# A change to a kernel

A Trainium2 kernel in Tile. Each change is traced through the code before it is run; then its result is given, and at the end why.

## The inputs

From the reference program:

~~~python
D_MODEL = 1024
BATCH = 1
SEQ = 512
DEPTH = 2
HALF = D_MODEL // 2
HGRN_HEADS = 4
HGRN_DIM = HALF // HGRN_HEADS
HGRN_CHUNK = 64
FOX_HEADS = 8
FOX_DIM = HALF // FOX_HEADS
LRU_WIDTH = HALF
LRU_BLOCKS = 8
LRU_BLOCK_DIM = LRU_WIDTH // LRU_BLOCKS
LRU_C = 8.0
CONV_WIDTH = 4
SB_HEADS = 8
SB_DIM = HALF // SB_HEADS
Q_BLOCK = 128
D_FF = -(-8 * D_MODEL // (3 * 256)) * 256
N_EVEN = (DEPTH + 1) // 2
N_ODD = DEPTH // 2
ALPHA = (2 * DEPTH) ** 0.25
BETA = (8 * DEPTH) ** -0.25
EVEN_IN = 7 * HALF + FOX_HEADS
ODD_IN = 2 * LRU_WIDTH + 3 * HALF
EPS = 1e-5
kernel_name = 'hybrid_hgrn2_fox_rglru_stickbreaking'
_drawn_inputs = setup_inputs
def setup_inputs(seed: int = 0) -> dict:
    key = jax.random.key(seed)
    ks = jax.random.split(key, 24)
    f32 = jnp.float32
    nrm = lambda k, shp, s: jax.random.normal(k, shp, f32) * s
    x = jax.random.normal(ks[0], (BATCH, SEQ, D_MODEL), f32)
    ev_w_in = nrm(ks[1], (N_EVEN, D_MODEL, EVEN_IN), D_MODEL ** -0.5)
    ev_fox_bf = 1.0 + nrm(ks[2], (N_EVEN, FOX_HEADS), 0.1)
    hgrn_lb = nrm(ks[3], (DEPTH + 1, HALF), 0.1)
    ev_hgrn_norm_g = 1.0 + nrm(ks[4], (N_EVEN, HGRN_DIM), 0.02)
    ev_w_out = nrm(ks[5], (N_EVEN, D_MODEL, D_MODEL), BETA * D_MODEL ** -0.5)
    od_w_in = nrm(ks[6], (N_ODD, D_MODEL, ODD_IN), D_MODEL ** -0.5)
    od_conv_w = nrm(ks[7], (N_ODD, CONV_WIDTH, LRU_WIDTH), CONV_WIDTH ** -0.5)
    od_conv_b = nrm(ks[8], (N_ODD, LRU_WIDTH), 0.02)
    od_gate_a_w = nrm(ks[9], (N_ODD, LRU_BLOCKS, LRU_BLOCK_DIM, LRU_BLOCK_DIM), LRU_BLOCK_DIM ** -0.5)
    od_gate_a_b = nrm(ks[10], (N_ODD, LRU_WIDTH), 0.02)
    od_gate_x_w = nrm(ks[11], (N_ODD, LRU_BLOCKS, LRU_BLOCK_DIM, LRU_BLOCK_DIM), LRU_BLOCK_DIM ** -0.5)
    od_gate_x_b = nrm(ks[12], (N_ODD, LRU_WIDTH), 0.02)
    a_c = jax.random.uniform(ks[13], (N_ODD, LRU_WIDTH), f32, 0.9, 0.999) ** (1.0 / LRU_C)
    od_lru_lambda = jnp.log(a_c) - jnp.log1p(-a_c)
    od_w_out = nrm(ks[14], (N_ODD, D_MODEL, D_MODEL), BETA * D_MODEL ** -0.5)
    ffn_w13 = nrm(ks[15], (DEPTH, D_MODEL, 2 * D_FF), D_MODEL ** -0.5)
    ffn_w2 = nrm(ks[16], (DEPTH, D_FF, D_MODEL), BETA * D_FF ** -0.5)
    ln_g = 1.0 + nrm(ks[17], (DEPTH, 2, D_MODEL), 0.02)
    ln_b = nrm(ks[18], (DEPTH, 2, D_MODEL), 0.02)
    return {'x': x, 'ev_w_in': ev_w_in, 'ev_fox_bf': ev_fox_bf, 'hgrn_lb': hgrn_lb,
            'ev_hgrn_norm_g': ev_hgrn_norm_g, 'ev_w_out': ev_w_out, 'od_w_in': od_w_in,
            'od_conv_w': od_conv_w, 'od_conv_b': od_conv_b, 'od_gate_a_w': od_gate_a_w,
            'od_gate_a_b': od_gate_a_b, 'od_gate_x_w': od_gate_x_w, 'od_gate_x_b': od_gate_x_b,
            'od_lru_lambda': od_lru_lambda, 'od_w_out': od_w_out, 'ffn_w13': ffn_w13,
            'ffn_w2': ffn_w2, 'ln_g': ln_g, 'ln_b': ln_b}
def setup_inputs(seed=0):
    import zlib
    import numpy as np
    out = dict(_drawn_inputs(seed))
    spreads = {}
    factors = {'ev_fox_bf': 64.0,
     'hgrn_lb': 6.913,
     'ev_hgrn_norm_g': 28.056,
     'od_conv_b': 3.891,
     'od_gate_a_b': 64.0,
     'od_gate_x_b': 64.0}
    for name, (base, spread) in spreads.items():
        noise = np.random.default_rng([zlib.crc32(name.encode()), seed]).standard_normal(out[name].shape)
        drawn = base * np.exp(spread * noise) if base else spread * noise
        out[name] = __import__('jax').numpy.asarray(drawn.astype(out[name].dtype))
    for name, factor in factors.items():
        out[name] = (out[name] * factor).astype(out[name].dtype)
    return out
~~~

## The kernel

This version passes the check below.

~~~python
from contextlib import ExitStack
import concourse.bass as bass
import concourse.tile as tile
from concourse import mybir
from concourse._compat import with_exitstack
F32 = mybir.dt.float32
F32R = mybir.dt.float32r
BF16 = mybir.dt.bfloat16
U8 = mybir.dt.uint8
AF = mybir.ActivationFunctionType
ALU = mybir.AluOpType
AX = mybir.AxisListType
P = 128
T = 512
D = 1024
NTB = T // P
NKB = D // P
NFB = 22
EPS = 1e-5
EXP_MAX = 41.0
ALPHA = 4.0 ** 0.25
LEVELS = (64, 32, 16, 8, 4, 2, 1)
C_LB = 0
C_NG = 12
C_BF = 13
C_LOSEL = 14
C_CW = 16
C_CB = 32
C_BA = 36
C_BX = 40
C_LAM = 44
NPP = 48
S_IA, S_FA, S_QA, S_GA, S_VB, S_QB, S_KB, S_WO0 = 0, 4, 8, 12, 16, 20, 24, 28
S_FFN0 = 36
FFN_CHUNKS = 2 * NFB + NFB
S_XR = S_FFN0 + FFN_CHUNKS
S_GR, S_QD, S_KD, S_VD, S_WO1 = S_XR + 4, S_XR + 8, S_XR + 12, S_XR + 16, S_XR + 20
S_FFN1 = S_XR + 28
NCHUNK = S_FFN1 + FFN_CHUNKS
BANKS = {"g": 2, "s": 2, "sc": 1, "ho": 1, "pt": 1, "po": 1}
EARLY = (S_IA, S_IA + 1, S_IA + 2, S_IA + 3)
W2_PARTS = (((0, 8), (8, 16), (16, 18), (18, 22)), ((0, 8), (8, 16), (16, 22)))
H2 = T // 2
class Trunk:
    def __init__(self, tc, ctx, ins, out):
        self.tc, self.nc, self.out = tc, tc.nc, out
        self.ins = ins
        self.cp = ctx.enter_context(tc.tile_pool(name="cp", bufs=1))
        tile_ = lambda n, shape, dt=F32: setattr(self, n, self.cp.tile(shape, dt, name=n))
        tile_("par", [P, NPP])
        tile_("fill", [P, 320])
        for n in ("one", "eps", "nhalf"):
            tile_(n, [P, 1])
        for n in ("lb", "oml", "sp4"):
            tile_(n, [P, 4])
        tile_("ident", [P, P])
        for n in ("identb", "foxmask", "sbmask"):
            tile_(n, [P, P], BF16)
        self.sm = ctx.enter_context(tc.tile_pool(name="sm", bufs=1))
        self.bp = ctx.enter_context(tc.tile_pool(name="bp", bufs=1))
        self.sb = ctx.enter_context(tc.tile_pool(name="sb", bufs=1))
        self.ph = None
        self.pp = ctx.enter_context(tc.tile_pool(name="pp", bufs=1, space=bass.MemoryType.PSUM))
        self.n = 0
        self.hp = 1
    def nm(self, s):
        self.n += 1
        return f"{s}_{self.n}"
    def newest(self):
        return self.nc.cur_bb.bb.instructions[-1]
    def behind(self, ins, other):
        self.tc.add_manual_dep(ins, other.name, mybir.DependencyInfo(
            mybir.DependencyClass.NoSync, mybir.DependencyReason.DATA), reason="behind")
    def phase(self, name, **slots):
        self.slots = slots
        return self.tc.tile_pool(name=name, bufs=1)
    def t2k(self, s, shape=None, dt=F32, tag="t"):
        return self.ph.tile(shape or [P, T], dt, tag=tag, bufs=self.slots[tag], name=self.nm(s))
    def small(self, s, shape):
        return self.sm.tile(shape, F32, tag="sm", bufs=16, name=self.nm(s))
    def act(self, s):
        return self.sb.tile([P, T], F32R, tag="act", bufs=16, name=self.nm(s))
    def bank(self, tag, s="ps"):
        return self.pp.tile([P, T], F32, tag=tag, bufs=BANKS[tag], name=self.nm(s))
    def setup(self):
        nc, ins = self.nc, self.ins
        cp = self.cp
        nc.scalar.preload_act_table_set("natural_log_exp_and_others")
        bp = self.bp
        self.xh = bp.tile([P, NKB, T], F32R, name="xh")
        self.xl = bp.tile([P, NKB, T], F32R, name="xl")
        self.xt = bp.tile([P, NTB, D], F32, name="xt")
        self.start()
        nc.scalar.dma_start(self.par, ins["par"])
        nc.gpsimd.memset(self.one, 1.0)
        nc.gpsimd.memset(self.eps, EPS)
        nc.gpsimd.memset(self.nhalf, -0.5)
        self.setup_lb()
    def start(self):
        nc = self.nc
        warm = self.sb.tile([P, T], BF16, tag="gb", bufs=1, name="warm")
        nc.vector.memset(warm, 0.0)
        wp = self.bank("s", "warm")
        for _ in range(9):
            nc.tensor.matmul(wp, warm[:, 0:P], warm, start=True, stop=True)
        xs = self.xt.rearrange("p b (k t) -> p (b k) t", t=T)
        ws = []
        for idx in (S_FA, S_QA):
            ws.append((self.sb.tile([P, D], F32, tag="ws", bufs=2, name=self.nm("ws")),
                       self.sb.tile([P, D], F32R, tag="wh", bufs=5, name=self.nm("wh")),
                       self.sb.tile([P, D], F32R, tag="wl", bufs=5, name=self.nm("wl")), idx))
        third = [self.sb.tile([P, T], F32, tag="act", bufs=16, name=self.nm("ws")) for _ in range(2)]
        ws.append((None, self.sb.tile([P, D], F32R, tag="wh", bufs=5, name=self.nm("wh")),
                   self.sb.tile([P, D], F32R, tag="wl", bufs=5, name=self.nm("wl")), S_GA))
        cuts = (0, 1, 2, 4, 8)
        for n, (k0, k1) in enumerate(zip(cuts, cuts[1:])):
            c = slice(k0 * P, k1 * P)
            half = slice(k0 % 4 * P, (k1 - 1) % 4 * P + P)
            sts = [ws[0][0][:, c], ws[1][0][:, c], third[k0 // 4][:, half]]
            nc.sync.dma_start(xs[:, k0, :], self.ins["xT"][:, k0, :])
            for i, st in enumerate(sts):
                (nc.scalar if i and not n else nc.sync).dma_start(st, self.ins["wst"][ws[i][3]][:, c])
            for kb in range(k0 + 1, k1):
                nc.sync.dma_start(xs[:, kb, :], self.ins["xT"][:, kb, :])
            self.put(sts[0], ws[0][1][:, c], ws[0][2][:, c])
            self.put(xs[:, k0, :], self.xh[:, k0, :], self.xl[:, k0, :])
            for i in (1, 2):
                self.put(sts[i], ws[i][1][:, c], ws[i][2][:, c])
            for kb in range(k0 + 1, k1):
                self.put(xs[:, kb, :], self.xh[:, kb, :], self.xl[:, kb, :])
        self.first = [self.bank("ggs"[i], "pj") for i in range(3)]
        for kb in range(NKB):
            k = slice(kb * P, (kb + 1) * P)
            for (st, hi, lo, idx), ps in zip(ws, self.first):
                self.mm3(ps, hi[:, k], lo[:, k], self.xh[:, kb, :], self.xl[:, kb, :], kb == 0, kb == NKB - 1)
    def setup0(self):
        nc, ins, ph = self.nc, self.ins, self.ph
        self.c16 = ph.tile([16, T], F32R, name="c16")
        self.q2 = [ph.tile([P, T], F32R, name=f"q2{e}") for e in range(2)]
        self.k2 = [ph.tile([P, T], F32R, name=f"k2{e}") for e in range(2)]
        for e in range(2):
            o = slice(64 - 64 * e, P - 64 * e)
            nc.gpsimd.memset(self.q2[e][o].bitcast(F32), 0.0)
            nc.gpsimd.memset(self.q2[e][o.start:o.start + 2].bitcast(F32), 1.0)
            nc.gpsimd.memset(self.k2[e][o].bitcast(F32), 0.0)
        self.cmean = self.odd.tile([P, P], F32, name="cmean")
        nc.gpsimd.memset(self.cmean, 1.0 / P)
        self.ones = self.odd.tile([P, P], F32, name="ones")
        nc.gpsimd.memset(self.ones, 1.0)
    def constants(self):
        nc, ins, ph, cp = self.nc, self.ins, self.ph, self.cp
        cst = self.sb.tile([P, 3, P], F32, tag="gb", bufs=1, name="cst")
        nc.sync.dma_start(cst, ins["cst"])
        cp_ = nc.gpsimd.tensor_copy
        cp_(self.ident, cst[:, 0, :])
        cp_(self.identb, cst[:, 0, :])
        cp_(self.foxmask, cst[:, 1, :])
        cp_(self.sbmask, cst[:, 2, :])
        self.lvl = self.odd.tile([P, len(LEVELS), 64], U8, name="lvl")
        lst = self.t2k("lst", [P, len(LEVELS), 64], tag="E")
        nc.sync.dma_start(lst, ins["lvl"])
        nc.gpsimd.tensor_copy(self.lvl, lst)
    def setup_lb(self):
        nc, cp = self.nc, self.cp
        lbv = self.par[:, C_LB:C_LB + 12].rearrange("p (h r) -> p h r", r=3)
        mx = self.small("mx", [P, 4])
        nc.vector.tensor_reduce(mx, lbv, axis=AX.X, op=ALU.max)
        d = self.small("d", [P, 4, 3])
        nc.vector.tensor_tensor(d, lbv, mx.unsqueeze(2).to_broadcast([P, 4, 3]), ALU.subtract)
        e = self.small("e", [P, 4, 3])
        nc.scalar.activation(e, d, AF.Exp)
        s = self.small("s", [P, 4])
        nc.vector.tensor_reduce(s, e, axis=AX.X, op=ALU.add)
        r = self.small("r", [P, 4])
        nc.vector.reciprocal(r, s)
        nc.vector.tensor_tensor(self.lb, e[:, :, 0], r, ALU.mult)
        q = self.small("q", [P, 4])
        nc.vector.tensor_tensor(q, e[:, :, 1], e[:, :, 2], ALU.add)
        nc.vector.tensor_tensor(self.oml, q, r, ALU.mult)
    def weights_early(self, idx):
        nc = self.nc
        hi, lo = [self.sb.tile([P, D], F32R, tag=n, bufs=5, name=self.nm(n)) for n in ("wh", "wl")]
        for i in range(2):
            c = slice(i * T, (i + 1) * T)
            st = self.sb.tile([P, T], F32, tag="act", bufs=16, name=self.nm("ws"))
            nc.sync.dma_start(st, self.ins["wst"][idx][:, c])
            self.put(st, hi[:, c], lo[:, c])
        return hi, lo
    def weights(self, idx, ahead=False):
        nc = self.nc
        if idx in EARLY:
            return self.weights_early(idx)
        st = self.sb.tile([P, D], F32, tag="ws", bufs=2, name=self.nm("ws"))
        nc.sync.dma_start(st, self.ins["wst"][idx])
        self.wdma = self.newest()
        if ahead:
            hi, lo = [self.t2k(n, [P, D], F32R, n) for n in ("wah", "wal")]
        else:
            hi, lo = [self.sb.tile([P, D], F32R, tag=n, bufs=5, name=self.nm(n)) for n in ("wh", "wl")]
        with self.tc.high_priority(offset=self.hp):
            nc.scalar.copy(hi, st)
            nc.vector.tensor_tensor(lo, st,     hi.bitcast(F32), ALU.subtract)
        return hi, lo
    def put(self, dst, hi, lo):
        self.nc.scalar.copy(hi, dst)
        self.nc.vector.tensor_tensor(lo, dst, hi.bitcast(F32), ALU.subtract)
    def mm3(self, ps, ah, al, bh, bl, first, last, **kw):
        mm = self.nc.tensor.matmul
        mm(ps, ah, bh, start=first, stop=False, **kw)
        mm(ps, ah, bl, start=False, stop=False, **kw)
        mm(ps, al, bh, start=False, stop=last, **kw)
    def gemm_ws(self, w, ps, c0=0, c1=T):
        hi, lo = w
        for kb in range(NKB):
            k = slice(kb * P, (kb + 1) * P)
            self.mm3(ps[:, c0:c1], hi[:, k], lo[:, k], self.xh[:, kb, c0:c1], self.xl[:, kb, c0:c1],
                     kb == 0, kb == NKB - 1)
    def proj(self, idx):
        w = self.weights(idx)
        ps = self.bank("g", "pj")
        self.gemm_ws(w, ps)
        return ps
    def proj_halves(self, ws):
        pss = [self.bank("ggss"[i], "pj") for i in range(4)]
        for c in (0, 256):
            for w, ps in zip(ws, pss):
                self.gemm_ws(w, ps, c, c + 256)
        return pss
    def proj_tok(self, idx, sink):
        ws = [self.weights(idx + j) for j in range(4)]
        for tb in range(NTB):
            t = slice(tb * P, (tb + 1) * P)
            ps = self.bank("g", "pv")
            for kb in range(NKB):
                hi, lo = ws[kb // 2]
                c = slice((kb % 2) * T, (kb % 2) * T + T)
                self.mm3(ps, self.xh[:, kb, t], self.xl[:, kb, t], hi[:, c], lo[:, c], kb == 0, kb == NKB - 1)
            sink(tb, ps)
    def values(self, idx):
        v = [self.t2k("v", tag="v") for _ in range(NTB)]
        self.proj_tok(idx, lambda tb, ps: self.nc.scalar.copy(v[tb], ps))
        return v
    def ln_params(self, i):
        nc = self.nc
        gb = self.sb.tile([P, 2, D], F32, tag="gb", bufs=1, name=self.nm("gb"))
        for j in range(2):
            nc.sync.dma_start(gb[:, j, :], self.ins["lnp"][i, j:j + 1, :].to_broadcast([P, D]))
        return gb
    def ln(self, tb, gb, last, st):
        nc = self.nc
        y = self.xt[:, tb, :]
        mv = self.small("mv", [P, 2])
        nc.vector.bn_aggr(mv, st)
        ve = self.small("ve", [P, 1])
        nc.vector.tensor_scalar(ve, mv[:, 1:2], EPS, None, ALU.add)
        rs = self.small("rs", [P, 1])
        nc.gpsimd.tensor_tensor(rs, ve, self.nhalf, ALU.pow)
        for h in range(2):
            c = slice(h * T, (h + 1) * T)
            nc.vector.scalar_tensor_tensor(y[:, c], y[:, c], mv[:, 0:1], gb[:, 0, c], ALU.subtract, ALU.mult)
            nc.vector.scalar_tensor_tensor(y[:, c], y[:, c], rs, gb[:, 1, c], ALU.mult, ALU.add)
            self.lnlast = self.newest()
            if last:
                (nc.scalar if h else nc.sync).dma_start(self.out[tb * P:(tb + 1) * P, c], y[:, c])
                continue
            ps = self.bank(("pt", "po")[h], "tr")
            for j in range(4):
                nc.tensor.transpose(ps[:, j * P:(j + 1) * P], y[:, h * T + j * P:h * T + (j + 1) * P], self.ident)
            o = (slice(None), slice(4 * h, 4 * h + 4), slice(tb * P, (tb + 1) * P))
            pv = ps.rearrange("p (j t) -> p j t", t=P)
            nc.scalar.copy(self.xh[o], pv)
            nc.vector.tensor_tensor(self.xl[o], pv, self.xh[o].bitcast(F32), ALU.subtract)
    def add_res(self, tb, h, ps, first, op=ALU.add):
        y = self.xt[:, tb, h * T:(h + 1) * T]
        if first:
            self.nc.vector.scalar_tensor_tensor(y, y, ALPHA, ps, ALU.mult, op)
        else:
            self.nc.vector.tensor_tensor(y, y, ps, op)
    def out_rows(self, acts, base, lnidx=None, nxt=None, fin=False):
        n = len(acts)
        ws = [None, None]
        def piece(tb, h):
            t = slice(tb * P, (tb + 1) * P)
            ps = self.bank("g", "po")
            for kb, (ah, al) in enumerate(acts):
                hi, lo = ws[h][kb // 2]
                c = slice((kb % 2) * T, (kb % 2) * T + T)
                self.mm3(ps, ah[:, t], al[:, t], hi[:, c], lo[:, c], kb == 0, kb == n - 1)
            self.add_res(tb, h, ps, lnidx is None)
        def load(h):
            ws[h] = [self.weights(base + h * (n // 2) + j, fin and h * (n // 2) + j >= 4) for j in range(n // 2)]
        if lnidx is None:
            for h in range(2):
                load(h)
                for tb in range(NTB):
                    piece(tb, h)
            return
        load(0)
        load(1)
        gb = self.ln_params(lnidx)
        wa = []
        if nxt:
            wa += [self.weights(nxt + i, True) for i in range(2)]
        for tb in range(NTB):
            st = self.small("st", [P, 2, 6])
            for h in range(2):
                piece(tb, h)
                self.nc.vector.bn_stats(st[:, h, :], self.xt[:, tb, h * T:(h + 1) * T])
            self.ln(tb, gb, fin, st)
            if nxt and tb == 1:
                with self.tc.issue_after(self.lnlast):
                    wa += [self.weights(nxt + i, True) for i in range(2, 4)]
        return wa
    def out_stream(self, acts, base, first):
        n = len(acts)
        for h in range(2):
            pss = [self.bank((("g", "g", "s", "s"), ("sc", "ho", "pt", "po"))[h][i], "po") for i in range(NTB)]
            for j in range(n // 2):
                hi, lo = self.weights(base + h * (n // 2) + j)
                for i in range(2):
                    kb = 2 * j + i
                    ah, al = acts[kb]
                    c = slice(i * T, (i + 1) * T)
                    for tb in range(NTB):
                        t = slice(tb * P, (tb + 1) * P)
                        self.mm3(pss[tb], ah[:, t], al[:, t], hi[:, c], lo[:, c], kb == 0, kb == n - 1)
            for tb in range(NTB):
                self.add_res(tb, h, pss[tb], first)
    def fm(self, tag):
        if tag == "act":
            return self.sb.tile([P, 2, H2], F32R, tag="act", bufs=16, name=self.nm("fm"))
        return self.t2k("fm", [P, 2, H2], F32R, "fm")
    def put2(self, src):
        hi, lo = self.fm("act"), self.fm("fm")
        self.put(src, hi, lo)
        return hi, lo
    def forms(self, s):
        nc = self.nc
        q = s.rearrange("p a (h t) -> p (a h) t", t=H2)
        uv = self.put2(q[:, 0:4:2, :])
        d = self.t2k("d", [P, 2, H2], tag="d")
        nc.vector.tensor_tensor(d, q[:, 0:4:3, :], q[:, 1:2, :].to_broadcast([P, 2, H2]), ALU.subtract)
        dd = self.put2(d)
        v1 = self.fm("act")
        self.put(q[:, 3, :], v1[:, 0, :], v1[:, 1, :])
        nc.vector.scalar_tensor_tensor(q[:, 1, :], d[:, 0, :], -1.0, q[:, 3, :], ALU.mult, ALU.subtract)
        nc.vector.scalar_tensor_tensor(q[:, 0, :], q[:, 1, :], -1.0, q[:, 2, :], ALU.mult, ALU.subtract)
        ee = self.put2(q[:, 0:2, :])
        at = lambda p, i: (p[0][:, i, :], p[1][:, i, :])
        return {"u0": at(uv, 0), "v0": at(uv, 1), "u0-u1": at(dd, 0), "v1-u1": at(dd, 1),
                "s4": at(ee, 0), "s2": at(ee, 1), "v1": (v1[:, 0, :], v1[:, 1, :])}
    def products7(self, fs, base, first):
        nc = self.nc
        n = len(fs)
        seen = set()
        def load(dst, j, k, c, add=False):
            src = self.ins["wst"][base + (k - 1) * n + 2 * c + j - 1]
            if add:
                nc.gpsimd.dma_start(dst, src, accum_op=ALU.add)
            else:
                nc.sync.dma_start(dst, src)
        def split(st):
            hi, lo = [self.sb.tile([P, D], F32R, tag=t, bufs=5, name=self.nm(t)) for t in ("wh", "wl")]
            with self.tc.high_priority(offset=self.hp):
                self.put(st, hi, lo)
            return hi, lo
        def held(tag, j):
            ts = [self.t2k("w" + tag, [P, D], tag=tag) for _ in range(n // 2)]
            for c, t in enumerate(ts):
                load(t, j, j, c)
            return ts
        def plain(j, k):
            ws = []
            for c in range(n // 2):
                st = self.sb.tile([P, D], F32, tag="ws", bufs=2, name=self.nm("ws"))
                load(st, j, k, c)
                ws.append(split(st))
            return ws
        def summed(ts, nxt=None):
            ws = []
            for c, t in enumerate(ts):
                ws.append(split(t))
                if nxt:
                    load(t, *nxt, c, True)
            return ws
        def product(ws, name, ps, start=False, stop=False):
            for m, f in enumerate(fs):
                (hi, lo), (ah, al) = ws[m // 2], f[name]
                c = slice(m % 2 * T, m % 2 * T + T)
                for b in range(2):
                    t = slice(b * P, (b + 1) * P)
                    self.mm3(ps[b], ah[:, t], al[:, t], hi[:, c], lo[:, c], start and m == 0, stop and m == n - 1,
                             skip_group_check=True)
        def result(i, k, ps, op):
            for b in range(2):
                self.add_res(2 * (i - 1) + b, k - 1, ps[b], first and (i, k) not in seen, op)
            seen.add((i, k))
        a = [self.bank(t, "fa") for t in ("sc", "ho")]
        c = [self.bank(t, "fc") for t in ("pt", "po")]
        x, y = held("wah", 1), held("wal", 2)
        product(summed(x, (1, 2)), "u0", a, True)
        result(1, 1, a, ALU.add)
        product(summed(x, (2, 2)), "v1-u1", c, True)
        result(2, 2, c, ALU.subtract)
        product(summed(x, (2, 1)), "s2", a)
        result(1, 2, a, ALU.subtract)
        product(summed(y, (1, 2)), "s4", c, stop=True)
        result(1, 2, c, ALU.subtract)
        product(summed(y), "u0-u1", a)
        result(2, 2, a, ALU.subtract)
        d = [self.bank("s", "fd") for _ in range(2)]
        product(plain(2, 1), "v0", d, True, True)
        result(1, 1, d, ALU.add)
        product(summed(x), "v1", a, stop=True)
        result(2, 1, a, ALU.add)
    def ffn(self, base, wa, lnidx, nxt=None):
        nc = self.nc
        idx = base
        parts = W2_PARTS[nxt is None]
        for pi, (k0, k1) in enumerate(parts):
            seven = k1 - k0 == 8
            acts, fs = [], []
            blocks = list(range(k0, k1))
            if pi == 0:
                groups = [[0, 1]] + [[k] for k in range(2, k1)]
            else:
                groups = [[k] for k in blocks]
            for g in groups:
                ws, pss = [], []
                for k in g:
                    for _ in range(2):
                        ws.append(wa.pop(0) if wa else self.weights(idx))
                        pss.append(self.bank("gs"[k % 2], "pf"))
                        idx += 1
                if len(g) > 1:
                    for c in range(2):
                        for w, ps in zip(ws, pss):
                            self.gemm_ws(w, ps, c * 256, c * 256 + 256)
                else:
                    for w, ps in zip(ws, pss):
                        self.gemm_ws(w, ps)
                for i, k in enumerate(g):
                    pa, pb = pss[2 * i], pss[2 * i + 1]
                    if k % 2 == 0:
                        s = self.t2k("s", [P, 2, T], tag="s")
                    h = s[:, k % 2, :]
                    nc.scalar.activation(h, pa, AF.Silu)
                    nc.vector.tensor_tensor(h, h, pb, ALU.mult)
                    if not seven:
                        hh, hl = self.act("hh"), self.act("hl")
                        self.put(h, hh, hl)
                        acts.append((hh, hl))
                    elif k % 2:
                        fs.append(self.forms(s))
            if pi == len(parts) - 1:
                wa = self.out_rows(acts, idx, lnidx, nxt, nxt is None)
            elif seven:
                self.products7(fs, idx, pi == 0)
            else:
                self.out_stream(acts, idx, pi == 0)
            idx += k1 - k0
        return wa
    def hgrn_head(self, h, z=None, qp=None, gp=None):
        nc = self.nc
        A = nc.scalar.activation
        if z is None:
            z = self.proj(S_FA + h)
        e = self.t2k("e", tag="E")
        nc.vector.tensor_scalar(e, z, -EXP_MAX, None, ALU.max)
        A(e, e, AF.Exp, scale=-1.0)
        L = self.t2k("L", tag="E")
        A(L, e, AF.Ln, bias=self.one)
        bb = self.t2k("bb", [P, 2, T], tag="bb")
        b = bb[:, 1, :]
        A(b, e, AF.Ln, bias=self.one, scale=self.lb[:, h:h + 1])
        nc.vector.tensor_tensor(b, b, L, ALU.subtract)
        for c in range(4):
            cc = slice(c * P, (c + 1) * P)
            nc.vector.tensor_tensor_scan(b[:, cc], self.ones, b[:, cc], 0.0, ALU.mult, ALU.add)
        nc.scalar.mul(bb[:, 0, :], b, -1.0)
        A(L, L, AF.Exp, scale=-1.0)
        kq = self.t2k("kq", [P, 2, T], tag="kq")
        k, q = kq[:, 0, :], kq[:, 1, :]
        nc.vector.scalar_tensor_tensor(k, e, self.oml[:, h:h + 1], L, ALU.mult, ALU.mult)
        if qp is None:
            qp = self.proj(S_QA + h)
        nc.scalar.copy(q, qp)
        if gp is None:
            gp = self.proj(S_GA + h)
        G = self.t2k("G", tag="G")
        nc.vector.tensor_scalar(G, gp, -EXP_MAX, None, ALU.max)
        A(G, G, AF.Exp, scale=-1.0)
        A(G, G, AF.Ln, bias=self.one)
        A(G, G, AF.Exp, scale=-1.0)
        nc.vector.scalar_tensor_tensor(G, gp, self.par[:, C_NG:C_NG + 1], G, ALU.mult, ALU.mult)
        if h == 0:
            self.va = self.values(S_IA)
            self.constants()
        v = self.va
        hs = slice(h * P, (h + 1) * P)
        acc = self.t2k("acc", tag="acc")
        ps = self.bank("sc", "dg")
        for c in range(4):
            cc = slice(c * P, (c + 1) * P)
            nc.tensor.matmul(ps[:, cc], k[:, cc], q[:, cc], start=True, stop=True)
        nc.vector.tensor_tensor(acc.rearrange("p (c t) -> p c t", t=P), ps.rearrange("p (c t) -> p c t", t=P),
                                self.ident.unsqueeze(1).to_broadcast([P, 4, P]), ALU.mult)
        kd = self.t2k("kd", tag="E")
        b3 = b[:, 0:384].rearrange("p (c t) -> p c t", t=P)
        kd3 = kd[:, 0:384].rearrange("p (c t) -> p c t", t=P)
        nc.vector.tensor_tensor(kd3, b3[:, :, P - 1:P].to_broadcast([P, 3, P]), b3, ALU.subtract)
        A(kd[:, 0:384], kd[:, 0:384], AF.Exp)
        nc.vector.tensor_tensor(kd[:, 0:384], kd[:, 0:384], k[:, 0:384], ALU.mult)
        pt = self.bank("ho", "kt")
        for c in range(3):
            cc = slice(c * P, (c + 1) * P)
            nc.tensor.transpose(pt[:, cc], kd[:, cc], self.ident)
        kdt = self.t2k("kdt", tag="ks")
        nc.scalar.copy(kdt[:, 0:384], pt[:, 0:384])
        pst = self.bank("ho", "st")
        for c in range(3):
            cc = slice(c * P, (c + 1) * P)
            nc.tensor.matmul(pst[:, cc], kdt[:, cc], v[c][:, hs], start=True, stop=True)
        for l0 in range(0, len(LEVELS), 2):
            group = list(enumerate(LEVELS))[l0:l0 + 2]
            Es = []
            for li, w in group:
                n = T // (2 * w)
                vw = lambda a: a.rearrange("p (n two w) -> p n two w", two=2, w=w)
                E = self.t2k("E", tag="E")
                halves = lambda a: bass.AP(tensor=a.tensor, offset=a.offset,
                                           ap=[a.ap[0], [2 * w, n], [T + w, 2], [1, w]])
                mid = bass.AP(tensor=bb.tensor, offset=bb.offset + T + w - 1,
                              ap=[bb.ap[0], [2 * w, n], [-T, 2], [0, w]])
                nc.vector.tensor_tensor(vw(E), halves(bb), mid, ALU.add)
                A(E, E, AF.Exp)
                nc.vector.tensor_tensor(vw(E), vw(E), halves(kq), ALU.mult)
                Es.append(E)
            made = self.newest()
            ps = self.bank("sc", "sc")
            for g, (li, w) in enumerate(group):
                E = Es[g]
                for c in range(4):
                    cc = slice(c * P, (c + 1) * P)
                    rhs = E[:, cc].rearrange("p (n two w) -> p n two w", two=2, w=w)[:, :, 1, :]
                    for u in (0, 64)[:1 if w == 64 else 2]:
                        nc.tensor.matmul(ps[u:u + 64, g * 256 + c * 64:g * 256 + (c + 1) * 64],
                                         E[:, c * P + u:c * P + u + 64], rhs, start=True, stop=True)
                        if not (g or c or u):
                            self.behind(self.newest(), made)
            for g, (li, w) in enumerate(group):
                m = slice(0, 64 if w == 64 else P)
                lv = self.lvl[m, li, :].unsqueeze(1).to_broadcast([m.stop, 4, 64])
                nc.vector.copy_predicated(
                    acc[m].rearrange("p (c n two w) -> p c n two w", c=4, two=2, w=w)[:, :, :, 1, :],
                    lv.rearrange("p c (n w) -> p c n w", w=w),
                    ps[m, g * 256:g * 256 + 256].rearrange("p (c n w) -> p c n w", c=4, w=w))
        eb = self.t2k("eb", tag="es")
        A(eb, b, AF.Exp)
        st = self.t2k("stt", tag="ks")
        nc.vector.tensor_copy(st[:, 0:P], pst[:, 0:P])
        for c in (1, 2):
            cc = slice(c * P, (c + 1) * P)
            nc.vector.scalar_tensor_tensor(st[:, cc], st[:, (c - 1) * P:c * P], eb[:, (c + 1) * P - 1:(c + 1) * P],
                                           pst[:, cc], ALU.mult, ALU.add)
        nc.vector.tensor_tensor(eb[:, P:T], eb[:, P:T], q[:, P:T], ALU.mult)
        po = self.bank("ho", "o")
        for c in range(4):
            cc = slice(c * P, (c + 1) * P)
            nc.tensor.matmul(po[:, cc], v[c][:, hs], acc[:, cc], start=True, stop=c == 0)
            if c:
                nc.tensor.matmul(po[:, cc], st[:, (c - 1) * P:c * P], eb[:, cc], start=False, stop=True)
        sq = self.t2k("sq", tag="es")
        A(sq, po, AF.Square)
        pm = self.bank("sc", "ms")
        nc.tensor.matmul(pm, self.cmean, sq, start=True, stop=True)
        A(sq, pm, AF.Ln, bias=self.eps)
        A(sq, sq, AF.Exp, scale=-0.5)
        nc.vector.tensor_tensor(sq, sq, po, ALU.mult)
        nc.vector.tensor_tensor(sq, sq, G, ALU.mult)
        yh, yl = self.act("yh"), self.act("yl")
        self.put(sq, yh, yl)
        return yh, yl
    def fox_gates(self):
        nc = self.nc
        st = self.t2k("wfs", [P, NKB * 32], tag="p")
        nc.sync.dma_start(st, self.ins["wfb"])
        xs = self.xt.rearrange("p b (k t) -> p (b k) t", t=T)
        pf = self.bank("g", "pf4")
        for i in range(2):
            for g in range(4):
                kb = 4 * i + g
                nc.tensor.matmul(pf[32 * g:32 * g + 32, :], st[:, 32 * kb:32 * kb + 32], xs[:, kb, :], start=i == 0,
                                 stop=i == 1)
        f4 = self.t2k("f4", tag="pT")
        nc.scalar.copy(f4, pf)
        fold = self.odd.tile([P, 16], F32, name="fold")
        nc.vector.tensor_reduce(fold, self.ident.rearrange("p (g m) -> p m g", m=32)[:, 0:16, :], axis=AX.X, op=ALU.add)
        ps = self.bank("g", "pfb")
        nc.tensor.matmul(ps[0:16, :], fold, f4, start=True, stop=True)
        bf = self.par[0:16, C_BF:C_BF + 1]
        a = self.t2k("fa", tag="p")
        m = self.t2k("fm", tag="p")
        nc.scalar.activation(a[0:16], ps[0:16, :], AF.Abs, bias=bf)
        nc.scalar.activation(a[0:16], a[0:16], AF.Exp, scale=-1.0)
        nc.scalar.activation(a[0:16], a[0:16], AF.Ln, bias=self.one[0:16])
        nc.vector.tensor_scalar(m[0:16], ps[0:16, :], bf, 0.0, ALU.add, ALU.min)
        nc.vector.tensor_tensor(a[0:16], a[0:16], m[0:16], ALU.subtract)
        nc.gpsimd.memset(m[0:16], 1.0)
        nc.vector.tensor_tensor_scan(a[0:16], m[0:16], a[0:16], 0.0, ALU.mult, ALU.add)
        h16 = self.t2k("c16h", [16, T], F32R, tag="pT")
        nc.scalar.copy(h16, a[0:16])
        nc.vector.scalar_tensor_tensor(self.c16, h16.bitcast(F32), self.par[0:16, C_LOSEL:C_LOSEL + 1], a[0:16],
                                       ALU.mult, ALU.add)
    def qk_pair(self, iq, ik, low, high=None):
        nc = self.nc
        hv = (slice(0, 64), slice(64, P))
        if self.qk4:
            x = self.sb.tile([P, 4, T], F32R, tag="gb", bufs=1, name=self.nm("qk"))
            qs, ks = (x[:, 0, :], x[:, 1, :]), (x[:, 2, :], x[:, 3, :])
        else:
            qs, ks = [[self.t2k("qk", dt=F32R, tag="qk") for _ in range(2)] for _ in range(2)]
        qp = self.proj(iq)
        for e, d in enumerate(hv):
            nc.scalar.mul(qs[e][d], qp[d], 0.125)
            if high:
                nc.scalar.mul(high[e][d], qp[d], 0.125)
            nc.vector.scalar_tensor_tensor(qs[e][hv[1 - e]], qp[d], 0.125, qs[e][d].bitcast(F32), ALU.mult,
                                           ALU.subtract)
        kp = self.proj(ik)
        for e, d in enumerate(hv):
            nc.scalar.copy(ks[e][d], kp[d])
            (nc.vector.tensor_copy if self.qk4 else nc.scalar.copy)(ks[e][hv[1 - e]], kp[d])
            nc.vector.tensor_tensor(low[e][d], kp[d], ks[e][d].bitcast(F32), ALU.subtract)
        return qs, ks
    def fox_pair(self, hp, v):
        nc = self.nc
        A = nc.scalar.activation
        k2 = self.k2
        for e in range(2):
            o, h = 64 - 64 * e, 2 * hp + e
            nc.gpsimd.dma_start(k2[e][o:o + 2].bitcast(F32), self.c16[2 * h:2 * h + 2].bitcast(F32))
        q, k = self.qk_pair(S_QB + hp, S_KB + hp, k2, self.q2)
        yh, yl = self.act("yh"), self.act("yl")
        po = self.bank("po", "po")
        pT = self.t2k("pT", [P, 20 * P], tag="pT")
        at = ((15, -6), (1, 5))
        for i in range(NTB):
            n = (i + 1) * P
            c = slice(i * P, n)
            both = 2 * n <= T
            ss = []
            for e in range(2):
                if e and both:
                    s = ss[0][0], n
                else:
                    s = self.bank("s", "s"), 0
                ss.append(s)
                ps = s[0][:, s[1]:s[1] + n]
                nc.tensor.matmul(ps, q[e][:, c], k[e][:, 0:n], start=True, stop=False)
                nc.tensor.matmul(ps, self.q2[e][:, c], k2[e][:, 0:n], start=False, stop=False)
                nc.tensor.matmul(ps[:, c], self.identb, self.foxmask, start=False, stop=True)
            nm, rs, ri = [self.small(x, [P, 2]) for x in ("nm", "rs", "ri")]
            if both:
                nc.vector.tensor_reduce(nm, ss[0][0][:, 0:2 * n].rearrange("p (e n) -> p e n", e=2), axis=AX.X,
                                        op=ALU.max, negate=True)
            for e in range(2):
                ps = ss[e][0][:, ss[e][1]:ss[e][1] + n]
                if not both:
                    nc.vector.tensor_reduce(nm[:, e:e + 1], ps, axis=AX.X, op=ALU.max, negate=True)
                p = self.t2k("p", tag="p")
                A(p[:, 0:n], ps, AF.Exp, bias=nm[:, e:e + 1], accum_out=rs[:, e:e + 1])
                nc.vector.reciprocal(ri[:, e:e + 1], rs[:, e:e + 1])
                A(p[:, 0:n], p[:, 0:n], AF.Copy, scale=ri[:, e:e + 1])
                if not (both and e):
                    pt = self.bank("pt", "pt")
                t0 = n if both and e else 0
                o, step = at[e]
                for j in range(i + 1):
                    m = j if step > 0 else i - j
                    nc.tensor.transpose(pt[:, t0 + m * P:t0 + (m + 1) * P], p[:, j * P:(j + 1) * P], self.ident)
                lo = o + i + (0 if step > 0 else i * step)
                dst = bass.AP(tensor=pT.tensor, offset=pT.offset + lo * P,
                              ap=[pT.ap[0], [abs(step) * P, i + 1], [1, P]])
                nc.vector.tensor_copy(dst, pt[:, t0:t0 + n].rearrange("p (j t) -> p j t", t=P))
        cp = self.newest()
        for j in range(NTB):
            for e in range(2):
                h = 2 * hp + e
                x = (at[e][0] + at[e][1] * j + j) * P
                nc.tensor.matmul(po[64 * e:64 * e + 64, j * P:T], v[j][:, h * 64:h * 64 + 64], pT[:, x:x + T - j * P],
                                 start=j == 0, stop=j == NTB - 1)
                if j == 0 and e == 0:
                    self.behind(self.newest(), cp)
        self.put(po, yh, yl)
        return yh, yl
    def layer0(self):
        nc = self.nc
        self.setup0()
        self.qk4 = True
        ya, yb = [], []
        for h in range(4):
            ya.append(self.hgrn_head(h, *(self.first if h == 0 else ())))
            if h == 0:
                self.fox_gates()
                vb = self.values(S_VB)
                with self.tc.issue_after(self.wdma):
                    nc.sync.dma_start(self.xt, self.ins["x"].rearrange("(b p) d -> p b d", p=P))
            yb.append(self.fox_pair(h, vb))
            if h == 3:
                self.out_rows([ya[0], yb[0], ya[1], yb[1]], S_WO0)
        return [ya[2], yb[2], ya[3], yb[3]]
    def griffin(self, xr):
        nc, cp = self.nc, self.cp
        A = nc.scalar.activation
        par = self.par
        lam = par[:, C_LAM:C_LAM + 4]
        ab = self.small("ab", [P, 4])
        A(ab, lam, AF.Abs)
        A(ab, ab, AF.Exp, scale=-1.0)
        d = self.small("d", [P, 4])
        nc.vector.tensor_scalar(d, ab, 2.0, None, ALU.add)
        nc.vector.reciprocal(d, d)
        s = self.small("s", [P, 4])
        nc.vector.tensor_tensor(s, ab, d, ALU.mult)
        s2 = self.small("s2", [P, 4])
        nc.vector.tensor_tensor(s2, s, s, ALU.mult)
        acc = self.small("acc", [P, 4])
        nc.vector.tensor_scalar(acc, s2, 1.0 / 17, 1.0 / 15, ALU.mult, ALU.add)
        for m in (13, 11, 9, 7, 5, 3, 1):
            nc.vector.tensor_tensor(acc, acc, s2, ALU.mult)
            nc.vector.tensor_scalar(acc, acc, 1.0 / m, None, ALU.add)
        nc.vector.tensor_tensor(acc, acc, s, ALU.mult)
        mn = self.small("mn", [P, 4])
        nc.vector.tensor_scalar(mn, lam, -1.0, 0.0, ALU.mult, ALU.max)
        sp4 = self.sp4
        nc.vector.scalar_tensor_tensor(sp4, acc, 2.0, mn, ALU.mult, ALU.add)
        nc.vector.tensor_scalar(sp4, sp4, 4.0, None, ALU.mult)
        gw = [self.t2k("gw", [P, 4, P], tag="qk") for _ in range(2)]
        for i in range(2):
            nc.scalar.dma_start(gw[i], self.ins["gw"][i])
        st = []
        igs, gts = [self.t2k("ig", [P, 20 * P], tag="pT") for _ in range(2)]
        for j in range(4):
            ps = xr[j]
            xp = self.sb.tile([P, T], F32, tag="act", bufs=16, name=self.nm("xp"))
            nc.scalar.copy(xp, ps)
            xc = self.t2k("xc", tag="l")
            w = lambda t: par[:, C_CW + 4 * j + t:C_CW + 4 * j + t + 1]
            nc.vector.tensor_scalar(xc, xp, w(3), par[:, C_CB + j:C_CB + j + 1], ALU.mult, ALU.add)
            for t in (1, 2, 3):
                nc.vector.scalar_tensor_tensor(xc[:, t:T], xp[:, 0:T - t], w(3 - t), xc[:, t:T], ALU.mult, ALU.add)
            pa = self.bank("sc", "pa")
            nc.tensor.matmul(pa, gw[0][:, j, :], xc, start=True, stop=True)
            px = self.bank("ho", "px")
            nc.tensor.matmul(px, gw[1][:, j, :], xc, start=True, stop=True)
            r = self.t2k("r", tag="z")
            A(r, pa, AF.Sigmoid, bias=par[:, C_BA + j:C_BA + j + 1])
            ig = igs[:, j * T:(j + 1) * T]
            A(ig, px, AF.Sigmoid, bias=par[:, C_BX + j:C_BX + j + 1])
            A(r, r, AF.Tanh, scale=sp4[:, j:j + 1])
            tanh = self.newest()
            nc.vector.tensor_tensor(ig, ig, xc, ALU.mult)
            st.append((r, ig))
        with self.tc.issue_after(tanh):
            nc.scalar.preload_act_table_set("natural_log_exp_and_others")
            pre = self.newest()
        for j in range(4):
            t, ix = st[j]
            dn = self.t2k("dn", tag="l")
            nc.vector.tensor_scalar(dn, t, 0.5, 0.5, ALU.mult, ALU.add)
            w = self.t2k("w", tag="l")
            with self.tc.issue_after(pre):
                A(w, dn, AF.Ln)
            A(w, w, AF.Exp, scale=-1.0)
            nc.vector.tensor_tensor(dn, dn, w, ALU.mult)
            nc.vector.tensor_scalar(dn, dn, -1.0, 2.0, ALU.mult, ALU.add)
            nc.vector.tensor_tensor(w, w, dn, ALU.mult)
            nc.vector.tensor_scalar(t, t, 1e-19, None, ALU.max)
            with self.tc.issue_after(pre):
                A(t, t, AF.Ln)
            A(t, t, AF.Exp, scale=0.5)
            fin = self.newest()
            nc.vector.tensor_tensor(ix, ix, t, ALU.mult)
            nc.vector.tensor_tensor(ix, ix, w, ALU.mult)
            nc.vector.tensor_scalar(w, w, 1.0, None, ALU.subtract)
            nc.vector.tensor_tensor_scan(ix, w, ix, 0.0, ALU.mult, ALU.add)
        for j in range(4):
            nc.scalar.copy(gts[:, j * T:(j + 1) * T], self.proj(S_GR + j))
        with self.tc.issue_after(fin):
            A(gts[:, 0:4 * T], gts[:, 0:4 * T], AF.Gelu_apprx_tanh)
            gi = self.newest()
        with self.tc.issue_after(gi):
            nc.scalar.preload_act_table_set("natural_log_exp_and_others")
        ys = []
        for j in range(4):
            ix = st[j][1]
            nc.vector.tensor_tensor(ix, ix, gts[:, j * T:(j + 1) * T], ALU.mult)
            yh, yl = self.act("yh"), self.act("yl")
            self.put(ix, yh, yl)
            ys.append((yh, yl))
        return ys
    def sb_pair(self, hp, v):
        nc = self.nc
        A = nc.scalar.activation
        q, k = self.qk_pair(S_QD + hp, S_KD + hp, self.kz)
        yh, yl = self.act("yh"), self.act("yl")
        po = self.bank("ho", "po")
        tiles = (((0, 3, 0),), ((1, 3, 0),), ((0, 2, 0), (0, 0, 384)), ((1, 2, 0), (1, 0, 384)), ((0, 1, 0), (1, 1, 256)))
        pT = self.t2k("pT", [P, 20 * P], tag="pT")
        at = ((15, -6), (1, 5))
        rev = lambda a: a[:, ::-1]
        for ti, parts in enumerate(tiles):
            tag = "zl"[ti % 2]
            l = self.t2k("l", tag=tag)
            ps = self.bank(("s", "s", "sc")[ti % 3], "z")
            for e, i, o in parts:
                n = (i + 1) * P
                c = slice(i * P, n)
                nc.tensor.matmul(ps[:, o:o + n], q[e][:, c], k[e][:, 0:n], start=True, stop=False)
                nc.tensor.matmul(ps[:, o:o + n], q[e][:, c], self.kz[e][:, 0:n], start=False, stop=False)
                nc.tensor.matmul(ps[:, o + i * P:o + n], self.identb, self.sbmask, start=False, stop=True)
            A(l, ps, AF.Abs)
            A(l, l, AF.Exp, scale=-1.0)
            A(l, l, AF.Ln, bias=self.one)
            nc.vector.scalar_tensor_tensor(l, ps, 0.0, l, ALU.max, ALU.add)
            for e, i, o in parts:
                r = rev(l[:, o:o + (i + 1) * P])
                nc.vector.tensor_tensor_scan(r, self.ones1[:, 0:(i + 1) * P], r, 0.0, ALU.mult, ALU.add)
            nc.vector.tensor_tensor(l, ps, l, ALU.subtract)
            pt = self.bank(("pt", "po")[ti % 2], "pt")
            for e, i, o in parts:
                b, step = at[e]
                for j in range(i + 1):
                    m = j if step > 0 else i - j
                    nc.tensor.transpose(pt[:, o + m * P:o + (m + 1) * P], l[:, o + j * P:o + (j + 1) * P], self.ident)
            for e, i, o in parts:
                b, step = at[e]
                lo = b + i + (0 if step > 0 else i * step)
                dst = bass.AP(tensor=pT.tensor, offset=pT.offset + lo * P,
                              ap=[pT.ap[0], [abs(step) * P, i + 1], [1, P]])
                A(dst, pt[:, o:o + (i + 1) * P].rearrange("p (j t) -> p j t", t=P), AF.Exp)
        cp = self.newest()
        for j in range(NTB):
            for e in range(2):
                h = 2 * hp + e
                x = (at[e][0] + at[e][1] * j + j) * P
                nc.tensor.matmul(po[64 * e:64 * e + 64, j * P:T], v[j][:, h * 64:h * 64 + 64], pT[:, x:x + T - j * P],
                                 start=j == 0, stop=j == NTB - 1)
                if j == 0 and e == 0:
                    self.behind(self.newest(), cp)
        self.put(po, yh, yl)
        return yh, yl
    def layer1(self, xr):
        self.qk4 = False
        self.kz = [self.t2k("kz", dt=F32R, tag="kz") for _ in range(2)]
        for e in range(2):
            self.nc.gpsimd.memset(self.kz[e][64 - 64 * e:P - 64 * e].bitcast(F32), 0.0)
        self.ones1 = self.t2k("ones", tag="one")
        self.nc.gpsimd.memset(self.ones1, 1.0)
        yc = self.griffin(xr)
        self.hp = 600
        v = self.values(S_VD)
        self.hp = 600
        yd = []
        for hp in range(4):
            yd.append(self.sb_pair(hp, v))
            if hp == 3:
                self.out_rows(yc, S_WO1)
        self.hp = 1
        return yd
@with_exitstack
def hybrid_trunk_kernel(ctx: ExitStack, tc: tile.TileContext, out, **ins):
    t = Trunk(tc, ctx, ins, out)
    t.setup()
    with t.phase("l0", v=8, p=2, pT=1, E=5, bb=1, kq=1, G=1, acc=1, ks=1, es=1) as t.ph, \
            tc.tile_pool(name="odd", bufs=1) as t.odd:
        y = t.layer0()
    with t.phase("f0", s=2, d=1, fm=12, wah=4, wal=4) as t.ph:
        wa = t.out_rows(y, S_WO0 + 4, 0, S_FFN0)
        wa = t.ffn(S_FFN0, wa, 1, S_XR)
        xr = t.proj_halves(wa)
    with t.phase("l1", v=4, qk=7, kz=2, z=5, l=4, pT=2, one=1) as t.ph:
        y = t.layer1(xr)
    with t.phase("f1", s=2, d=1, fm=12, wah=4, wal=4) as t.ph:
        wa = t.out_rows(y, S_WO1 + 4, 2, S_FFN1)
        t.ffn(S_FFN1, wa, 3)
def _ws(w):
    n = w.shape[1] // P
    return w.reshape(NKB, P, n, P).transpose(2, 1, 0, 3).reshape(n, P, D)
def _xs(w):
    return w.reshape(4, 2, P, T).transpose(0, 2, 1, 3).reshape(4, P, D)
def _rows(w, order):
    import numpy as np
    n = len(order) // 2
    r = np.stack([w[k * P:(k + 1) * P] for k in order])
    return r.reshape(n, 2, P, 2, T).transpose(3, 0, 2, 1, 4).reshape(2 * n, P, D)
def _ffn(w13, w2, w2_parts):
    import numpy as np
    a = _ws(w13[:, :NFB * P])
    b = _ws(w13[:, NFB * P:])
    ab = np.stack([a, b], 1).reshape(2 * NFB, P, D)
    parts = []
    for i, (k0, k1) in enumerate(w2_parts):
        parts.append(ab[2 * k0:2 * k1])
        parts.append(_rows(w2, [k0 + i for i in (0, 2, 1, 3, 4, 6, 5, 7)] if k1 - k0 == 8 else range(k0, k1)))
    return np.concatenate(parts)
def layout(inp):
    import numpy as np
    a = {k: np.ascontiguousarray(v) for k, v in inp.items()}
    f = np.float32
    x = a["x"].reshape(T, D)
    o = {"x": x, "xT": np.ascontiguousarray(x.reshape(T, NKB, P).transpose(2, 1, 0))}
    e = a["ev_w_in"][0]
    d = a["od_w_in"][0]
    H = T
    col = lambda w, i: w[:, i * H:(i + 1) * H]
    o["wst"] = np.concatenate([
        _xs(col(e, 2)), _ws(col(e, 1)), _ws(col(e, 0)), _ws(col(e, 3)), _xs(col(e, 6)), _ws(col(e, 4)), _ws(col(e, 5)),
        _rows(a["ev_w_out"][0], [0, 4, 1, 5]), _rows(a["ev_w_out"][0], [2, 6, 3, 7]), _ffn(a["ffn_w13"][0], a["ffn_w2"][0], W2_PARTS[0]),
        _ws(col(d, 0)), _ws(col(d, 1)), _ws(col(d, 2)), _ws(col(d, 3)), _xs(col(d, 4)),
        _rows(a["od_w_out"][0], range(4)), _rows(a["od_w_out"][0], range(4, 8)), _ffn(a["ffn_w13"][1], a["ffn_w2"][1], W2_PARTS[1])])
    assert o["wst"].shape == (NCHUNK, P, D)
    fb = e[:, 7 * H:].reshape(NKB, P, 8).transpose(1, 0, 2)
    o["wfb"] = np.ascontiguousarray(np.concatenate([np.repeat(fb, 2, 2), np.zeros((P, NKB, 16), f)], 2).reshape(P, NKB * 32))
    pr = np.zeros((P, NPP), f)
    ch = lambda v: v.reshape(4, P).T
    pr[:, C_LB:C_LB + 12] = a["hgrn_lb"].reshape(3, 4, P).transpose(2, 1, 0).reshape(P, 12)
    pr[:, C_NG] = a["ev_hgrn_norm_g"][0]
    pr[0:16, C_BF] = np.repeat(a["ev_fox_bf"][0], 2)
    pr[1:16:2, C_LOSEL] = -1.0
    pr[:, C_CW:C_CW + 16] = a["od_conv_w"][0].reshape(4, 4, P).transpose(2, 1, 0).reshape(P, 16)
    pr[:, C_CB:C_CB + 4] = ch(a["od_conv_b"][0])
    pr[:, C_BA:C_BA + 4] = ch(a["od_gate_a_b"][0])
    pr[:, C_BX:C_BX + 4] = ch(a["od_gate_x_b"][0])
    pr[:, C_LAM:C_LAM + 4] = ch(a["od_lru_lambda"][0])
    o["par"] = pr
    gw = np.zeros((2, P, 4, P), f)
    for i, n in enumerate(("od_gate_a_w", "od_gate_x_w")):
        w = a[n][0]
        for b in range(8):
            s = 64 * (b % 2)
            gw[i, s:s + 64, b // 2, s:s + 64] = w[b]
    o["gw"] = gw
    o["lnp"] = np.ascontiguousarray(
        np.stack([a["ln_g"].reshape(4, D), a["ln_b"].reshape(4, D)], 1))
    r = np.arange(P)
    cst = np.zeros((P, 3, P), f)
    cst[:, 0, :] = np.eye(P)
    cst[:, 1, :] = np.where(r[None, :] > r[:, None], -1e30, 0)
    cst[:, 2, :] = np.where(r[None, :] >= r[:, None], -1e30, 0)
    o["cst"] = cst
    lv = np.zeros((P, len(LEVELS), 64), f)
    for i, w in enumerate(LEVELS):
        t = np.arange(P).reshape(-1, 2, w)[:, 1, :].reshape(-1)
        m = (r[:, None] // (2 * w) == t[None, :] // (2 * w)) & (r[:, None] % (2 * w) < w)
        lv[:, i] = m
    o["lvl"] = lv
    return o
def kernel(**inputs):
    import concourse.bacc as bacc
    from concourse.bass_utils import run_bass_kernel_spmd
    import numpy as np
    ins = layout(inputs)
    nc = bacc.Bacc("TRN2", target_bir_lowering=False, num_devices=1)
    arrays = {f"in_{n}": v for n, v in ins.items()}
    aps = {n: nc.dram_tensor(f"in_{n}", v.shape, mybir.dt.from_np(v.dtype), kind="ExternalInput").ap()
           for n, v in ins.items()}
    out = nc.dram_tensor("out_y", (T, D), F32, kind="ExternalOutput").ap()
    with tile.TileContext(nc) as tc:
        hybrid_trunk_kernel(tc, out, **aps)
    r = run_bass_kernel_spmd(nc, [arrays], core_ids=[0])
    return r.results[0]["out_y"].reshape(1, T, D)
~~~

## The check

Each version is built for the chip and then run in the instruction-level simulator with its race detector on. The run must end, and the outputs must be finite and agree with the reference within bounds. A version can fail by a data race, a semaphore race, a deadlock, NaN or inf, wrong values, a read of memory that it has not written, or a refusal by the build. The simulator fills memory that was never written with NaN and refuses most reads of bytes that still belong to an earlier tile. Tile gives a tile its slot at its first write; tiles of one tag take their slots in the order in which the code first writes them, while other ready work may be reordered; a deadlock over slots is found when the kernel is built.

## Change 1, to the kernel above

~~~diff
--- before.py
+++ after.py
@@ -143,8 +143,8 @@
             nc.gpsimd.memset(self.q2[e][o].bitcast(F32), 0.0)
             nc.gpsimd.memset(self.q2[e][o.start:o.start + 2].bitcast(F32), 1.0)
             nc.gpsimd.memset(self.k2[e][o].bitcast(F32), 0.0)
-        self.cmean = self.odd.tile([P, P], F32, name="cmean")
-        nc.gpsimd.memset(self.cmean, 1.0 / P)
+        self.cmean = self.odd.tile([P, P], F32R, name="cmean")
+        nc.gpsimd.memset(self.cmean.bitcast(F32), 1.0 / P)
         self.ones = self.odd.tile([P, P], F32, name="ones")
         nc.gpsimd.memset(self.ones, 1.0)
     def constants(self):
@@ -573,7 +573,10 @@
         sq = self.t2k("sq", tag="es")
         A(sq, po, AF.Square)
         pm = self.bank("sc", "ms")
-        nc.tensor.matmul(pm, self.cmean, sq, start=True, stop=True)
+        sh, sl = self.t2k("sh", dt=F32R, tag="ks"), self.t2k("sl", dt=F32R, tag="E")
+        self.put(sq, sh, sl)
+        nc.tensor.matmul(pm, self.cmean, sh, start=True, stop=False)
+        nc.tensor.matmul(pm, self.cmean, sl, start=False, stop=True)
         A(sq, pm, AF.Ln, bias=self.eps)
         A(sq, sq, AF.Exp, scale=-0.5)
         nc.vector.tensor_tensor(sq, sq, po, ALU.mult)
~~~

### Trace

1. The diff, hunk by hunk.
- Hunk 1 (`setup0`): `cmean`, [128, 128] in pool `odd`, goes from F32 to F32R. The GpSimd memset of 1/128 now writes through `.bitcast(F32)`.
- Hunk 2 (`hgrn_head`, h = 0..3): adds `sh` ([128, 512] F32R, tag `ks`, 1 slot) and `sl` (same shape, tag `E`, 5 slots). `put` adds a ScalarE copy and a VectorE subtract. One fp32 matmul into `pm` (bank tag `sc`, 1 slot) becomes two float32r matmuls.

2. `cmean`. Is it written before its first read? The memset covers all 128 × 128 elements in `setup0`, ahead of head 0. Both dtypes take 4 bytes, so the size stays 512 B per partition. 1/128 is a power of two and survives mantissa rounding, so no low part is needed.

3. Is a float32r matmul operand allowed when its writer is a memset through an F32 view? The Trainium skill does not say. In the printed code `nc.gpsimd.memset(self.q2[e][o].bitcast(F32), 0.0)` writes rows of `q2`, which `fox_pair` uses as the stationary operand. `cmean` differs in having no F32R-typed writer at all. GpSimd writing SBUF is legal. The builder's check is not printed, so this stays a small open risk.

4. Tag `ks`, one slot. Order of first writes in a head: `kdt`, `st`, now `sh`.
- `kdt` is last read by the `pst` matmuls, before `nc.vector.tensor_copy(st[:, 0:P], pst[:, 0:P])`.
- `st` is last read by `matmul(po[:, cc], st[:, (c - 1) * P:c * P], eb[:, cc], ...)`, c = 1, 2, 3, columns 0:384.
- `sh` is first written by `nc.scalar.copy(hi, dst)` from `sq`, and `A(sq, po, AF.Square)` needs the whole of `po`, including the c = 3 matmul.
Does `sh` wait on a release that depends on `sh`? No: all readers of `st` lie upstream of `sq`. No line after the allocation names `st`.

5. Release of `sh`. Its readers are the subtract in `put` and the first `pm` matmul. The next tile on `ks` is `kdt` of head h+1. Do those readers depend on head h+1? They need `sq`, `sl`'s slot and `pm`'s slot. `pm` follows the last `sc` tile of the level loop, released by `copy_predicated`, which precedes `po` through `acc`. After h = 3 the slot is simply freed with the phase. No cycle forms here.

6. Tag `E`, five slots. Head 0 writes `e`, `L`, `lst`, `kd`, seven level tiles (groups of 2, 2, 2, 1), now `sl`: 12 tiles; heads 1 to 3 write 11. When `sl` is written, `e` and `L` were last read by the line making `k`, `kd` by its transposes, the level tiles by the `sc` matmuls, all upstream of `po`. Could head h+1 take the slots first? Tiles of one tag are first written in code order, so `e` of head h+1 comes after `sl` of head h. That delays the next head's front, a cost in time only: `e` waits with its `g` bank held, while `sl` needs no `g` bank (`po` is on `ho`, `pm` on `sc`). `fox_pair` uses neither `E` nor `ks`.

7. Space. `sh` and `sl` are 512 × 4 = 2048 B per partition, equal to `kdt` and `e`. Neither tag grows, and no PSUM tile is added.

8. Accumulation. `start=True, stop=False` writes all 128 partitions × 512 columns of `pm`; `start=False, stop=True` adds on the same elements. The Trainium skill, "PSUM — Partial Sum Buffer", states that a first matmul clears the bits of its own bank only, that a later one adds where the bit is set, and that matmuls complete in program order. Could another start clear these bits between the two? Only from the same bank, and `pm` holds the single `sc` slot until `A(sq, pm, AF.Ln, ...)` has read it.

9. Hazards and values. `put` writes all of `sh`, then `sl = sq - sh`, both inputs in SBUF from partition 0. `A(sq, pm, AF.Ln, bias=self.eps)` overwrites `sq`; it needs the second matmul, which needs `sl`, whose subtract is the last reader of the old `sq`. On ScalarE the new copy sits between Square and Ln; Copy is in every table set. Sum over partitions of (sh + sl)/128 equals the mean of `sq` to about fp32 accuracy. `sl` may be negative but is far smaller than `sh`, so the Ln argument stays positive.

10. Weighing. No race, slot cycle, unwritten read or growth was found. The riskiest new access is the write of `sh` into the one `ks` slot, closed by `A(sq, po, AF.Square)` standing behind every reader of `st`. The remaining risk is a build refusal over `cmean` (step 3). The version should pass.

Verdict before the run: it passes the check (chance of passing: 88 in 100).

### Result

The version passed the check. It also gave the right result on a Trainium2 chip.

## Why change 1 passed

A near version deadlocked:

~~~text
DeadlockException: Deadlock detected!
Tile sl_74_594 (needed by I-596, InstTensorTensor from kernel.py::206) is waiting for a slot of tag 'es' of pool 'l0' (bufs=1); all of that tag's slots are held by sq_71_590.
Tile E_178_1161 (needed by I-1162, InstTensorTensor from kernel.py::535) is waiting for a slot of tag 'E' of pool 'l0' (bufs=5); all of that tag's slots are held by E_172_1111, E_173_1115, E_175_1134, E_176_1138, kd_168_1097.
Tile dg_167_1091 (needed by I-1092, InstMatmult from kernel.py::505) is waiting for a slot of tag 'sc' of pool 'pp' (bufs=1); all of that tag's slots are held by ms_72_592.
[cut]
~~~

From that version to this one:

~~~diff
--- before.py
+++ after.py
@@ -574,5 +574,5 @@
         A(sq, po, AF.Square)
         pm = self.bank("sc", "ms")
-        sh, sl = self.t2k("sh", dt=F32R, tag="ks"), self.t2k("sl", dt=F32R, tag="es")
+        sh, sl = self.t2k("sh", dt=F32R, tag="ks"), self.t2k("sl", dt=F32R, tag="E")
         self.put(sq, sh, sl)
         nc.tensor.matmul(pm, self.cmean, sh, start=True, stop=False)
~~~

The place most open to a break was the choice of tag for `sl`. The deciding rule comes from Tile's slot allocation and the message: a tile gets its slot at its first write, and a slot is freed only after the last access of its holder.

`sl` is first written by `tensor_tensor(lo, dst, hi.bitcast(F32), ALU.subtract)`, which reads `sq`. In the near version `sl` is on `tag="es"`, and the phase has `es=1`. That slot belongs to `sq`, so the subtract needs a slot that `sq` cannot release until the subtract has run. The message names this: `sl_74_594` waits on `es`, held by `sq_71_590`.

The other two waits follow. `ms_72_592` took the one `sc` bank with the `sh` matmul and keeps it, because the second matmul lacks `sl`. `dg_167_1091` of a later head therefore waits. `E_178_1161` finds four level tiles and `kd_168_1097` in the five `E` slots, the level tiles likely waiting on `sc` for their matmuls. Tile found this while building, so no program existed.

`tag="E"` keeps this version right. All earlier `E` tiles of the head have their last readers upstream of `po`, hence of `sq`, and the next head's `e` is first written after `sl`. `sh` fits the single `ks` slot because every reader of `st` feeds `po`.

The trace in hindsight. Step 6 decided it: all earlier `E` tiles are released upstream of `po`, and the next head's tiles come after `sl`; its counts of 12 and 11 tiles recount correctly. Steps 4 and 5 closed the `ks` slot. Step 10 ranked `sh` as the riskiest access, while the near version broke on the tag of `sl`. Step 3 rested on a builder check that is not printed; the build accepted `cmean` written through the F32 view, and the chip run gave the right result. Steps 2 and 9 assumed how float32r rounds; the same runs settle the accuracy for these inputs.

To carry over. When a change adds a temporary tile on an existing Tile tag, list the holders of that tag's slots at the new tile's first write and check that one is released without depending on that write. A one-slot tag whose holder is an input of the writing instruction deadlocks at build.
